# Rounding and splitting of the output weights in `prepare`: the semaphores between the Activation and Vector engines

A Trainium2 kernel in raw Bass, reviewed for correctness before it was run.

## The reference

~~~python
import math
import jax, jax.numpy as jnp
from jax import lax
import numpy as np
D_MODEL = 1024
BATCH = 1
SEQ = 2048
DEPTH = 1
N_MEM = 256
GLA_HEADS = 4
GLA_DK = D_MODEL // 16
GLA_DV = D_MODEL // 8
GLA_RANK = 16
GLA_GATE_NORM = 16.0
GLA_CHUNK = 64
SB_HEADS = 4
SB_DH = D_MODEL // 16
SB_BLOCK = 128
SB_GROUPS = 8
MEM_HEADS = 4
MEM_DH = D_MODEL // 16
GLA_QK_W = GLA_HEADS * GLA_DK
GLA_V_W = GLA_HEADS * GLA_DV
SB_W = SB_HEADS * SB_DH
MEM_W = MEM_HEADS * MEM_DH
D_MIX = GLA_V_W + SB_W + MEM_W
SPLIT_NAMES = ("gla_q", "gla_k", "gla_v", "gla_gate", "gla_alpha",
               "sb_q", "sb_k", "sb_v", "sb_gate", "mem_q", "mem_gate")
SPLIT_SIZES = (GLA_QK_W, GLA_QK_W, GLA_V_W, GLA_V_W, GLA_RANK,
               SB_W, SB_W, SB_W, SB_W, MEM_W, MEM_W)
D_IN = 3088
ALPHA = (2.0 * DEPTH) ** 0.25
BETA = (8.0 * DEPTH) ** -0.25
LN_EPS = 1e-5
RMS_EPS = 1e-6
kernel_name = "gla_stickbreaking_memxattn_deepnorm_hybrid"
def _split_cols(proj):
    parts, off = [], 0
    for n in SPLIT_SIZES:
        parts.append(proj[..., off:off + n])
        off += n
    return parts
def _layer_norm(x, g, b):
    xf = x.astype(jnp.float32)
    mu = jnp.mean(xf, axis=-1, keepdims=True)
    var = jnp.mean(jnp.square(xf - mu), axis=-1, keepdims=True)
    return ((xf - mu) * lax.rsqrt(var + LN_EPS) * g + b).astype(x.dtype)
def _gla(q, k, v, log_a):
    B, T, H, dk = q.shape
    dv = v.shape[-1]
    n = T // GLA_CHUNK
    def to_chunks(t):
        return t.astype(jnp.float32).reshape(B, n, GLA_CHUNK, H, t.shape[-1]).transpose(1, 0, 3, 2, 4)
    qc = to_chunks(q) * (dk ** -0.5)
    kc, vc, gc = to_chunks(k), to_chunks(v), to_chunks(log_a)
    causal = jnp.asarray(np.tril(np.ones((GLA_CHUNK, GLA_CHUNK), dtype=bool)))
    def step(S, inp):
        qb, kb, vb, gb = inp
        G = jnp.cumsum(gb, axis=2)
        o_inter = jnp.einsum('bhck,bhkv->bhcv', qb * jnp.exp(G), S)
        diff = G[:, :, :, None, :] - G[:, :, None, :, :]
        decay = jnp.exp(jnp.where(causal[None, None, :, :, None], diff, -jnp.inf))
        A = jnp.einsum('bhik,bhjk,bhijk->bhij', qb, kb, decay)
        o_intra = jnp.einsum('bhij,bhjv->bhiv', A, vb)
        G_last = G[:, :, -1]
        k_dec = kb * jnp.exp(G_last[:, :, None, :] - G)
        S = jnp.exp(G_last)[..., None] * S + jnp.einsum('bhck,bhcv->bhkv', k_dec, vb)
        return S, o_inter + o_intra
    S0 = jnp.zeros((B, H, dk, dv), jnp.float32)
    _, o = lax.scan(step, S0, (qc, kc, vc, gc))
    return o.transpose(1, 0, 3, 2, 4).reshape(B, T, H, dv)
def _stick_breaking(q, k, v):
    B, T, H, d = q.shape
    nq = T // SB_BLOCK
    n_groups = math.gcd(nq, SB_GROUPS)
    gs = nq // n_groups
    qf = (q.astype(jnp.float32) * (d ** -0.5)).transpose(0, 2, 1, 3)
    kt = k.astype(jnp.float32).transpose(0, 2, 1, 3)
    vt = v.astype(jnp.float32).transpose(0, 2, 1, 3)
    tri_in = jnp.asarray(np.tril(np.ones((SB_BLOCK, SB_BLOCK), np.float32), -1))
    outs = []
    for g in range(n_groups):
        nb = (g + 1) * gs
        L = nb * SB_BLOCK
        k_g, v_g = kt[:, :, :L], vt[:, :, :L]
        tri_blk = jnp.asarray(np.tril(np.ones((nb, nb), np.float32), -1))
        key_pos = jnp.arange(L)
        q_g = qf[:, :, g * gs * SB_BLOCK:(g + 1) * gs * SB_BLOCK].reshape(
            B, H, gs, SB_BLOCK, d).transpose(2, 0, 1, 3, 4)
        starts = (g * gs + jnp.arange(gs, dtype=jnp.int32)) * SB_BLOCK
        def block(args, k_g=k_g, v_g=v_g, tri_blk=tri_blk, key_pos=key_pos, nb=nb, L=L):
            qblk, start = args
            z = jnp.einsum('bhqd,bhkd->bhqk', qblk, k_g)
            q_pos = start + jnp.arange(SB_BLOCK)
            mask = key_pos[None, :] < q_pos[:, None]
            lsn = jax.nn.log_sigmoid(-z)
            lf = jnp.where(mask, lsn, 0.0).reshape(B, H, SB_BLOCK, nb, SB_BLOCK)
            within = jnp.einsum('bhqnk,kj->bhqnj', lf, tri_in)
            across = jnp.einsum('bhqn,nm->bhqm', jnp.sum(lf, axis=-1), tri_blk)
            rest = (within + across[..., None]).reshape(B, H, SB_BLOCK, L)
            w = jnp.exp(jnp.where(mask, z + lsn + rest, -jnp.inf))
            return jnp.einsum('bhqk,bhkd->bhqd', w, v_g)
        o = lax.map(block, (q_g, starts))
        outs.append(o.transpose(1, 2, 0, 3, 4).reshape(B, H, gs * SB_BLOCK, d))
    o = jnp.concatenate(outs, axis=2)
    return o.transpose(0, 2, 1, 3).reshape(B, T, H * d)
def _mem_attn(q, mem, w_mkv):
    B, T, _ = q.shape
    kv = mem @ w_mkv
    km = kv[..., :MEM_W].reshape(B, N_MEM, MEM_HEADS, MEM_DH)
    vm = kv[..., MEM_W:].reshape(B, N_MEM, MEM_HEADS, MEM_DH)
    qh = q.reshape(B, T, MEM_HEADS, MEM_DH)
    s = jnp.einsum('bthd,bmhd->bhtm', qh, km).astype(jnp.float32) * (MEM_DH ** -0.5)
    p = jax.nn.softmax(s, axis=-1)
    o = jnp.einsum('bhtm,bmhd->bthd', p, vm.astype(jnp.float32))
    return o.reshape(B, T, MEM_W)
def _layer(x, mem, w_in, w_a2, b_a, gla_nw, w_mkv, w_out, ln_g, ln_b):
    B, T, _ = x.shape
    proj = x @ w_in
    gq, gk, gv, gg, ga, sq, sk, sv, sg, mq, mg = _split_cols(proj)
    log_a = jax.nn.log_sigmoid((ga @ w_a2 + b_a).astype(jnp.float32)) / GLA_GATE_NORM
    o_gla = _gla(gq.reshape(B, T, GLA_HEADS, GLA_DK), gk.reshape(B, T, GLA_HEADS, GLA_DK),
                 gv.reshape(B, T, GLA_HEADS, GLA_DV), log_a.reshape(B, T, GLA_HEADS, GLA_DK))
    o_gla = o_gla * lax.rsqrt(jnp.mean(jnp.square(o_gla), axis=-1, keepdims=True) + RMS_EPS) * gla_nw
    o_gla = o_gla.reshape(B, T, GLA_V_W)
    o_sb = _stick_breaking(sq.reshape(B, T, SB_HEADS, SB_DH), sk.reshape(B, T, SB_HEADS, SB_DH),
                           sv.reshape(B, T, SB_HEADS, SB_DH))
    o_mem = _mem_attn(mq, mem, w_mkv)
    mix = jnp.concatenate([o_gla * jax.nn.silu(gg.astype(jnp.float32)),
                           o_sb * jax.nn.silu(sg.astype(jnp.float32)),
                           o_mem * jax.nn.silu(mg.astype(jnp.float32))], axis=-1).astype(x.dtype)
    y = mix @ w_out
    return _layer_norm(ALPHA * x + y, ln_g, ln_b)
def setup_inputs(seed: int = 0) -> dict:
    key = jax.random.key(seed)
    ks = jax.random.split(key, 10)
    x = jax.random.normal(ks[0], (BATCH, SEQ, D_MODEL), jnp.float32)
    mem = jax.random.normal(ks[1], (BATCH, N_MEM, D_MODEL), jnp.float32)
    col_scale = np.full((D_IN,), D_MODEL ** -0.5, np.float32)
    off = 0
    for name, n in zip(SPLIT_NAMES, SPLIT_SIZES):
        if name in ("gla_v", "sb_v"):
            col_scale[off:off + n] *= BETA
        off += n
    w_in = jax.random.normal(ks[2], (DEPTH, D_MODEL, D_IN), jnp.float32) * jnp.asarray(col_scale)
    w_alpha2 = jax.random.normal(ks[3], (DEPTH, GLA_RANK, GLA_QK_W), jnp.float32) * GLA_RANK ** -0.5
    b_alpha = 0.1 * jax.random.normal(ks[4], (DEPTH, GLA_QK_W), jnp.float32)
    gla_norm_w = 1.0 + 0.02 * jax.random.normal(ks[5], (DEPTH, GLA_DV), jnp.float32)
    mkv_scale = np.concatenate([np.full((MEM_W,), D_MODEL ** -0.5, np.float32),
                                np.full((MEM_W,), D_MODEL ** -0.5 * BETA, np.float32)])
    w_mem_kv = jax.random.normal(ks[6], (DEPTH, D_MODEL, 2 * MEM_W), jnp.float32) * jnp.asarray(mkv_scale)
    w_out = jax.random.normal(ks[7], (DEPTH, D_MIX, D_MODEL), jnp.float32) * (D_MIX ** -0.5 * BETA)
    ln_g = 1.0 + 0.02 * jax.random.normal(ks[8], (DEPTH, D_MODEL), jnp.float32)
    ln_b = 0.02 * jax.random.normal(ks[9], (DEPTH, D_MODEL), jnp.float32)
    return {"x": x, "mem": mem, "w_in": w_in, "w_alpha2": w_alpha2, "b_alpha": b_alpha,
            "gla_norm_w": gla_norm_w, "w_mem_kv": w_mem_kv, "w_out": w_out,
            "ln_g": ln_g, "ln_b": ln_b}
def reference(x, mem, w_in, w_alpha2, b_alpha, gla_norm_w, w_mem_kv, w_out, ln_g, ln_b):
    for l in range(DEPTH):
        x = _layer(x, mem, w_in[l], w_alpha2[l], b_alpha[l], gla_norm_w[l], w_mem_kv[l],
                   w_out[l], ln_g[l], ln_b[l])
    return x
_drawn_inputs = setup_inputs
def setup_inputs(seed=0):
    import zlib
    import numpy as np
    out = dict(_drawn_inputs(seed))
    spreads = {}
    factors = {'mem': 6.657,
     'b_alpha': 6.255,
     'gla_norm_w': 43.02,
     'w_mem_kv': 5.744,
     'ln_g': 8.984,
     'ln_b': 8.555}
    for name, (base, spread) in spreads.items():
        noise = np.random.default_rng([zlib.crc32(name.encode()), seed]).standard_normal(out[name].shape)
        drawn = base * np.exp(spread * noise) if base else spread * noise
        out[name] = __import__('jax').numpy.asarray(drawn.astype(out[name].dtype))
    for name, factor in factors.items():
        out[name] = (out[name] * factor).astype(out[name].dtype)
    return out
~~~

## The kernel before

This version failed with a semaphore race:

~~~text
SemaphoreRace: Activation (I-7830) increments semaphore 166:wo_rounded from 4 to 5 and is not ordered after DVE (I-7863)'s wait for it >= 2, which can be met by DVE (I-7861) (incremented it to 2) and also by this update: on hardware the wait may pass after either.
~~~

Parts that the change does not touch are left out, as marked.

~~~python
import concourse.bass as bass
from concourse import mybir
from concourse.alu_op_type import AluOpType as ALU
from contextlib import ExitStack
F32 = mybir.dt.float32
F32R = mybir.dt.float32r
I32 = mybir.dt.int32
ACT = mybir.ActivationFunctionType
AX = mybir.AxisListType
ds = bass.ds
P = 128
T = 2048
D = 1024
KC = D // P
NT = T // P
BANK = 512
N_MEM = 256
GLA_H, DK, DV, RANK = 4, 64, 128, 16
SB_H, DH = 4, 64
MEM_H = 4
SCALE = DH ** -0.5
ALPHA = 2.0 ** 0.25
LN_EPS, RMS_EPS = 1e-5, 1e-6
GQ, GK, GV, GG, GA = 0, 256, 512, 1024, 1536
SQ, SK, SV, SG, MQ, MG = 1552, 1808, 2064, 2320, 2576, 2832
D_IN = 3088
HW = SB_H * DH
SIGMOID_SET, EXP_LN_SET = 2, 6
FIRST_COLS = [SQ, SQ + P, SK, SK + P, GV, GV + P, GV + 2 * P, GV + 3 * P, SV, SV + P]
GATES = [SG, SG + P, MG, MG + P]
REST_COLS = [c for h in range(SB_H) for c in (GQ + h * P, GG + h * P, GATES[h])] + [MQ, MQ + P, GA]
def make_identity(nc, ident):
    with ExitStack() as ctx:
        zeroed = ctx.enter_context(nc.semaphore("ident_zeroed"))
        made = ctx.enter_context(nc.semaphore("ident_made"))
# ... lines 36 to 43 left out
UNIT = 3 * KC
def w_columns(w_in, col):
    return w_in[0].rearrange("(k p) c -> p k c", p=P)[:, :, col:col + P]
def passes(w, x_hi, x_lo):
    w_hi, w_lo = w
    return [(k, wp, xp) for k in range(KC) for wp, xp in ((w_hi, x_hi), (w_hi, x_lo), (w_lo, x_hi))]
def turn_x(nc, x, w_in, cols, w_raw, w_first, w_next, x_hi, x_lo, qk_hi, qk_lo, ident):
    XS, US = 4, 4
    PAIR = 2 * P
    with ExitStack() as ctx:
        sb = lambda n, s, d=F32: ctx.enter_context(nc.sbuf_tensor(n, s, d))
        sem = lambda n: ctx.enter_context(nc.semaphore(n))
# ... lines 56 to 58 left out
        xt = ctx.enter_context(nc.psum_tensor("xt", [P, 2, D], F32))
        qa = ctx.enter_context(nc.psum_tensor("qa", [P, US, BANK], F32))
# ... lines 61 to 86 left out
        def _(sp):
# ... lines 88 to 91 left out
            for s in range(2):
                sp.dma_start(w_raw[s][:, :, :], w_columns(w_in, cols[s])).then_inc(w_loaded[s], 16)
            load_x(2)
            load_x(3)
# ... lines 96 to 105 left out
            for s in range(2):
                sp.dma_start(w_raw[s][:, :, :], w_columns(w_in, cols[2 + s])).then_inc(w_loaded[s], 16)
            for s in range(2, XS):
                reload(NT // XS - 2, s)
# ... lines 110 to 128 left out
        def _(act):
            for s in range(2):
                act.sem_inc(q_stored[s], 32)
            def tile(t, s, n):
                act.wait_ge(x_turned, t + 1)
                nc.scalar.activation(x_hi[:, :, ds(t * P, P)], xt[:, s % 2].rearrange("p (k t) -> p k t", t=P),
                                     ACT.Copy).then_inc(x_rounded, 1)
                if isinstance(t, int) and t == 1:
                    for g in range(2):
                        act.wait_ge(w_loaded[g], 16)
                        nc.scalar.activation(w_first[0][:, g], w_raw[g][:, :, :], ACT.Copy).then_inc(w_rounded, 1)
            def pair(j, parity):
                act.wait_ge(q_stored[parity], (j - parity) * 16 + 32)
                for g in range(2):
                    act.wait_ge(q_ready, j * 2 + (g + 1))
                    nc.scalar.activation(q_hi_out[:, 2 * parity + g, :], qa[:, 2 * parity + g, 0:PAIR],
                                         ACT.Copy).then_inc(q_rounded, 1)
                act.wait_ge(q_out, j * 2 + (US + 2))
                for parts, out in ((q_hi_out, qk_hi), (q_lo_out, qk_lo)):
# ... lines 148 to 153 left out
        def _(pool):
            for g in range(2):
                pool.wait_ge(w_loaded[g], 32)
                nc.gpsimd.tensor_copy(w_next[0][:, g], w_raw[g][:, :, :]).then_inc(next_rounded, 1)
        @block.vector
        def _(dve):
            dve.sem_inc(x_split, 2)
            dve.sem_inc(q_out, US)
            def tile(t, s, n):
# ... lines 163 to 165 left out
                if isinstance(t, int) and t == 1:
                    for g in range(2):
                        dve.wait_ge(w_rounded, g + 1)
                        nc.vector.tensor_tensor(w_first[1][:, g], w_raw[g][:, :, :], w_first[0][:, g].bitcast(F32),
                                                ALU.subtract).then_inc(w_split, 1)
            def pair(j, parity):
# ... lines 172 to 176 left out
            for g in range(2):
                dve.wait_ge(next_rounded, g + 1)
                nc.vector.tensor_tensor(w_next[1][:, g], w_raw[g][:, :, :], w_next[0][:, g].bitcast(F32), ALU.subtract)
def project_first(nc, w_in, cols, w_raw, w_pairs, x_hi, x_lo, qk_hi, qk_lo, v_nat, v_hi, v_lo):
    K_ROUNDS, V_ROUNDS = 1, 2
    ROUNDS = K_ROUNDS + V_ROUNDS + 1
    NU, NC = 8, T // BANK
    assert len(cols) == 2 * ROUNDS + 2
    SB_V = (K_ROUNDS + V_ROUNDS) * NU
    in_parts = list(range(K_ROUNDS * NU)) + list(range(SB_V, SB_V + NU))
    with ExitStack() as ctx:
        sb = lambda n, s, d=F32: ctx.enter_context(nc.sbuf_tensor(n, s, d))
        sem = lambda n: ctx.enter_context(nc.semaphore(n))
# ... lines 190 to 192 left out
        acc = ctx.enter_context(nc.psum_tensor("acc", [P, NU, BANK], F32))
# ... lines 194 to 203 left out
        def _(sp):
            for g in range(2, len(cols)):
                if g >= 4:
                    sp.wait_ge(w_split, g - 3)
                sp.dma_start(w_raw[g % 2][:, :, :], w_columns(w_in, cols[g])).then_inc(w_loaded[g % 2], 16)
        @block.gpsimd
        def _(pool):
            for g in range(2, len(cols)):
                r = g // 2
                pool.wait_ge(w_loaded[g % 2], r * 16)
                if r >= 2:
                    pool.wait_ge(acc_ready, (r - 1) * NU)
                nc.gpsimd.tensor_copy(w_pairs[r % 2][0][:, g % 2], w_raw[g % 2][:, :, :]).then_inc(w_rounded, 1)
        @block.tensor
        def _(pe):
# ... lines 219 to 240 left out
        def _(act):
# ... lines 242 to 244 left out
            def in_two(n):
                u = in_parts[n]
                act.wait_ge(acc_ready, u + 1)
                act.wait_ge(parts_stored[n % 2], (n // 2 + 1) * 32)
                nc.scalar.activation(hi_out[:, n % 2, :], acc[:, u % NU, :], ACT.Copy).then_inc(hi_done, 1)
                act.wait_ge(evacuated, NU + u + 1)
                for parts, k_out, v_out_ in ((hi_out, qk_hi, v_hi), (lo_out, qk_lo, v_lo)):
# ... lines 252 to 272 left out
        def _(dve):
            dve.sem_inc(evacuated, NU)
            def split_weights(g):
                r = g // 2
                dve.wait_ge(w_rounded, g - 1)
                nc.vector.tensor_tensor(w_pairs[r % 2][1][:, g % 2], w_raw[g % 2][:, :, :],
                                        w_pairs[r % 2][0][:, g % 2].bitcast(F32), ALU.subtract).then_inc(w_split, 1)
            split_weights(2)
# ... lines 281 to 293 left out
def stick_and_project(nc, w_in, cols, w_raw, w, x_hi, x_lo, qk_hi, qk_lo, v_hi, v_lo, projT, mq_hi, mq_lo, sbT, ident):
    PIECE = BANK
# ... lines 296 to 302 left out
    NP = len(pieces)
    last_piece = {p[0]: n for n, p in enumerate(pieces)}
    first_piece = {p[0]: n for n, p in reversed(list(enumerate(pieces)))}
    NC = T // BANK
    PER_HEAD = 3
    NU = PER_HEAD * NC
    TAIL = len(cols) - SB_H * PER_HEAD
    AB = 3
    OPENING = 3 * UNIT
    BESIDE = NP - 2
# ... lines 313 to 316 left out
    OT = 2
    assert NP % 4 == 0 and (2 * NU) % AB == 0 and NU % 2 == 0 and OPENING <= NC * UNIT
    LOADS = 6 * 16
    def is_gate(u):
        return u // NC > 0
    with ExitStack() as ctx:
        sb = lambda n, s, d=F32: ctx.enter_context(nc.sbuf_tensor(n, s, d))
        sem = lambda n: ctx.enter_context(nc.semaphore(n))
# ... lines 325 to 335 left out
        acc = ctx.enter_context(nc.psum_tensor("unit_acc", [P, AB, BANK], F32))
        zs = ctx.enter_context(nc.psum_tensor("zs", [P, 2, PIECE], F32))
        tb = ctx.enter_context(nc.psum_tensor("tb", [P, 2, BANK], F32))
        ob = ctx.enter_context(nc.psum_tensor("ob", [P, 2, P], F32))
# ... lines 340 to 374 left out
        def _(sp):
# ... lines 376 to 390 left out
            def load_weights(g):
                if g < len(cols):
                    sp.wait_ge(w_split, g)
                    sp.dma_start(w_raw[:, :, :], w_columns(w_in, cols[g])).then_inc(w_loaded, 16)
            def store_unit(u):
                g, c = u // NC, u % NC
# ... lines 397 to 451 left out
        def _(act):
# ... lines 453 to 455 left out
            def head(h, parity):
# ... lines 457 to 470 left out
                def round_wT(p):
# ... lines 472 to 474 left out
                    nc.scalar.activation(wT[:, p % 2, 0:n, 0, :], tb[:, p % 2, 0:n * P].rearrange("p (k q) -> p k q", q=P),
                                         ACT.Copy).then_inc(wt_rounded, 1)
                def round_weights(u):
                    g = parity * PER_HEAD + u // NC + 2
                    act.wait_ge(w_loaded, (h - parity) * (PER_HEAD * 16) + (g - 1) * 16)
                    act.wait_ge(acc_ready, h * NU + (u + 1 + AB))
                    nc.scalar.activation(w[0][:, g % 2], w_raw[:, :, :], ACT.Copy).then_inc(w_rounded, 1)
                sigmoids(0)
                sigmoids(1)
# ... lines 484 to 492 left out
            for u in range(SB_H * NU, len(cols) * NC):
                if u in mq_units:
                    act.wait_ge(acc_ready, u + 1 + AB)
                    act.wait_ge(stored[u % 2], (u // 2 + 1) * 16)
                    nc.scalar.activation(staged[:, u % 2, :].bitcast(F32R), acc[:, u % AB, :], ACT.Copy).then_inc(mq_rounded, 1)
                if u == (SB_H * PER_HEAD + 1) * NC - 1:
                    act.wait_ge(w_loaded, (len(cols) - 2) * 16)
                    act.wait_ge(acc_ready, u + 1 + AB)
                    nc.scalar.activation(w[0][:, 0, :, 0:RANK], w_raw[:, :, 0:RANK], ACT.Copy).then_inc(w_rounded, 1)
        @block.vector
        def _(dve):
# ... lines 504 to 510 left out
            def head(h, parity):
# ... lines 512 to 537 left out
                def split_weights(u):
                    s = slot(parity, u)
                    dve.wait_ge(w_rounded, h * PER_HEAD + (u // NC + 1))
                    nc.vector.tensor_tensor(w[1][:, s], w_raw[:, :, :], w[0][:, s].bitcast(F32),
                                            ALU.subtract).then_inc(w_split, 1)
                def finish(i):
# ... lines 544 to 571 left out
            for u in range(SB_H * NU, len(cols) * NC):
# ... lines 573 to 583 left out
                if u == (SB_H * PER_HEAD + 1) * NC - 1:
                    dve.wait_ge(w_rounded, SB_H * PER_HEAD + 1)
                    nc.vector.tensor_tensor(w[0][:, 0, :, RANK:2 * RANK], w_raw[:, :, 0:RANK], w[0][:, 0, :, 0:RANK].bitcast(F32),
                                            ALU.subtract).then_inc(w_split, 1)
        @block.tensor
# ... lines 589 to 602 left out
                                           start=(i == 0), stop=(i == UNIT - 1))
                    if i == UNIT - 1:
                        ins.then_inc(acc_ready, 1)
            def head(h, parity):
                def scores(p):
                    i, first, end, _ = pieces[p]
                    if p == first_piece[PIECE // P]:
                        pe.wait_ge(qk_loaded[1], h * LOADS + LOADS)
                    pe.wait_ge(sig_done, h * NP + (p + 1))
                    out, q = zs[:, p % 2, 0:end - first], q_both[:, i * P:(i + 1) * P]
                    nc.tensor.matmul(out, q, k_hi[:, first:end], start=True, stop=False)
                    nc.tensor.matmul(out, q, k_lo[:, first:end], start=False, stop=True).then_inc(z_ready, 1)
                def transpose(p):
                    i, first, end, _ = pieces[p]
                    pe.wait_ge(w_done, h * NP + (2 + p + 1))
                    pe.wait_ge(wt_done, h * NP + (p + 1))
                    for j in range((end - first) // P):
                        last = nc.tensor.transpose(tb[:, p % 2, j * P:(j + 1) * P],
                                                   prod[:, p % 2, 1 + j * P:1 + (j + 1) * P], ident[:])
                    last.then_inc(w_turned, 1)
                def product(p):
                    i, first, end, _ = pieces[p]
                    pe.wait_ge(wt_done, h * NP + (2 + p + 1))
                    if p == first_piece[i]:
                        pe.wait_ge(o_done, h * NT + (i + 1))
                    n = (end - first) // P
                    for j in range(n):
                        last = nc.tensor.matmul(ob[:, :, :], v_both[:, first // P + j, :, :],
                                                wT[:, p % 2, j, :, :], start=(p == first_piece[i] and j == 0),
                                                stop=(p == last_piece[i] and j == n - 1))
                    last.then_inc(av_done, 1)
                products(h, parity, 0, OPENING)
                pe.wait_ge(qk_loaded[0], h * LOADS + LOADS)
                scores(0)
                scores(1)
                pe.wait_ge(v_loaded, h * 32 + 32)
                for p in range(NP):
                    if p + 2 < NP:
                        scores(p + 2)
                    products(h, parity, products_before(p), products_before(p + 1))
                    transpose(p)
                    if p:
                        product(p - 1)
                product(NP - 1)
            heads(pe, head)
            products(0, 0, SB_H * NU * UNIT, (len(cols) - 1) * NC * UNIT)
            pe.wait_ge(w_split, len(cols))
            for c in range(NC):
                u = (len(cols) - 1) * NC + c
                pe.wait_ge(evacuated, u + 1)
                for k in range(KC):
                    for xp in (x_hi, x_lo):
                        last = nc.tensor.matmul(acc[:, u % AB, :], w[0][:, 0, k, :], xp[:, k, c * BANK:(c + 1) * BANK],
                                                start=(k == 0 and xp is x_hi), stop=(k == KC - 1 and xp is x_lo))
                last.then_inc(acc_ready, 1)
LEVELS = [64, 32, 16, 8, 4, 2, 1]
NL = len(LEVELS)
PAIRS = GLA_H // 2
W = PAIRS * P
MB = N_MEM // P
def prepare(nc, projT, mem, w_kv, w_alpha2, b_alpha, w_out, gsum, qk, fac, km_hi, km_lo, vm, w_hi, w_lo, level_mask, eye, ident):
    LA_C = BANK
    NLA = T // LA_C
    NL_OUT = PAIRS * NLA
    RS = 4
    with ExitStack() as ctx:
        sb = lambda n, s, d=F32: ctx.enter_context(nc.sbuf_tensor(n, s, d))
        sem = lambda n: ctx.enter_context(nc.semaphore(n))
        low = sb("low", [2 * RANK, T])
        w2 = sb("w2", [2 * RANK, GLA_H * DK])
        b2 = sb("b2", [P, PAIRS])
        logit = sb("logit", [P, PAIRS, T])
        soft = sb("soft", [P, PAIRS, T])
        within = sb("within", [P, T // 2])
        mem_in = sb("mem_in", [P, MB, D])
        memT = sb("memT", [P, KC, N_MEM])
        w_sb = sb("w_sb", [P, 2, KC, HW])
        w_raw = sb("wo_raw", [P, RS, D])
        ps = ctx.enter_context(nc.psum_tensor("pre_ps", [P, 8, BANK], F32))
        low_loaded, mem_loaded = sem("low_loaded"), sem("mem_loaded")
        wkv_loaded = [sem(f"wkv_loaded{n}") for n in range(2)]
        wo_loaded = [sem(f"wo_loaded{s}") for s in range(RS)]
        wo_rounded, wo_split = sem("wo_rounded"), sem("wo_split")
        logit_ready, logit_out = sem("logit_ready"), sem("logit_out")
        soft_step, log_done, dve_step, pool_step = sem("soft_step"), sem("log_done"), sem("pre_dve"), sem("pre_pool")
        summed, first_g, first_diffs, first_abs = sem("summed"), sem("first_g"), sem("first_diffs"), sem("first_abs")
        memT_ps, memT_done, kv_ps = sem("memT_ps"), sem("memT_done"), sem("kv_ps")
        km_done, km_copied, first_qk_loaded = sem("km_done"), sem("km_copied"), sem("first_qk_loaded")
        block = ctx.enter_context(nc.Block())
        @block.sync
        def _(sp):
            sp.dma_start(low[:, :], projT[GA:GA + 2 * RANK, :]).then_inc(low_loaded, 16)
            for part in range(2):
                sp.dma_start(w2[part * RANK:(part + 1) * RANK, :], w_alpha2[0]).then_inc(low_loaded, 16)
            with nc.allow_non_contiguous_dma(reason="256 biases, once"):
                sp.dma_start(b2[:, :], b_alpha[0].rearrange("(a p) -> p a", p=P)).then_inc(low_loaded, 16)
            sp.dma_start(mem_in[:, :, :], mem[0].rearrange("(b p) d -> p b d", p=P)).then_inc(mem_loaded, 16)
            def load_w_out(k):
                if k >= RS:
                    sp.wait_ge(wo_split, k - RS + 1)
                sp.dma_start(w_raw[:, k % RS], w_out[0, k * P:(k + 1) * P, :]).then_inc(wo_loaded[k % RS], 16)
            for n in range(2):
                for k in range(2 * n, 2 * n + 2):
                    load_w_out(k)
                sp.dma_start(w_sb[:, n], w_kv[0].rearrange("(k p) c -> p k c", p=P)[:, :, n * HW:(n + 1) * HW]
                             ).then_inc(wkv_loaded[n], 16)
            for k in range(4, KC):
                load_w_out(k)
            load_keys_queries(sp, projT, qk, 0, 0, first_qk_loaded)
            sp.wait_ge(km_done, 4)
            for km in (km_hi, km_lo):
                for half in range(2):
                    rows, other = slice(half * DH, (half + 1) * DH), slice((1 - half) * DH, (2 - half) * DH)
                    sp.dma_start(km[other, half::2, :].bitcast(F32), km[rows, half::2, :].bitcast(F32)).then_inc(km_copied, 16)
            sp.wait_ge(km_copied, 64)
            sp.wait_ge(first_qk_loaded, 32)
        @block.gpsimd
        def _(pool):
            nc.gpsimd.memset(level_mask[:, :, :], 1.0).then_inc(pool_step, 1)
            pool.wait_ge(pool_step, 1)
            for l, c in enumerate(LEVELS):
                for n, (base, sign) in enumerate(((0, 1), (c - 1, -1))):
                    view = level_mask[:, l, :].rearrange("p (h b r) -> p h b r", h=GLA_H, r=c)
                    nc.gpsimd.affine_select(out=view, in_=view, compare_op=ALU.is_ge, fill=0.0, base=base,
                                            pattern=[[0, GLA_H], [-2 * c * sign, P // (2 * c)], [0, c]],
                                            channel_multiplier=sign).then_inc(pool_step, 1)
                    pool.wait_ge(pool_step, 2 + 2 * l + n)
            pool.wait_ge(first_g, 1)
            subtract_references(nc, fac).then_inc(first_diffs, 1)
        @block.tensor
        def _(pe):
            pe.wait_ge(low_loaded, 64)
            for n in range(NL_OUT):
                a, c = n // NLA, n % NLA
                if n >= 2:
                    pe.wait_ge(logit_out, n - 1)
                nc.tensor.matmul(ps[:, n % 2, :], w2[:, a * P:(a + 1) * P], low[:, c * LA_C:(c + 1) * LA_C],
                                 start=True, stop=True).then_inc(logit_ready, 1)
            pe.wait_ge(mem_loaded, 16)
            for b in range(MB):
                for k in range(KC):
                    last = nc.tensor.transpose(ps[:, 2 + 2 * b + k // 4, k % 4 * P:(k % 4 + 1) * P],
                                               mem_in[:, b, k * P:(k + 1) * P], ident[:])
                last.then_inc(memT_ps, 1)
            pe.wait_ge(memT_done, MB)
            pe.wait_ge(wkv_loaded[0], 16)
            for a in range(2):
                for k in range(KC):
                    last = nc.tensor.matmul(ps[:, 6 + a, 0:N_MEM], w_sb[:, 0, k, a * P:(a + 1) * P], memT[:, k, :],
                                            start=(k == 0), stop=(k == KC - 1))
            last.then_inc(kv_ps, 1)
            pe.wait_ge(wkv_loaded[1], 16)
            for b in range(MB):
                for k in range(KC):
                    last = nc.tensor.matmul(ps[:, 2 + b, 0:HW], memT[:, k, b * P:(b + 1) * P], w_sb[:, 1, k, :],
                                            start=(k == 0), stop=(k == KC - 1))
            last.then_inc(kv_ps, 1)
        @block.scalar
        def _(act):
            for n in range(NL_OUT):
                a, c = n // NLA, n % NLA
                cols = slice(c * LA_C, (c + 1) * LA_C)
                act.wait_ge(logit_ready, n + 1)
                nc.scalar.activation(logit[:, a, cols], ps[:, n % 2, :], ACT.Identity, bias=b2[:, a:a + 1])
                nc.scalar.activation(soft[:, a, cols], ps[:, n % 2, :], ACT.Abs, bias=b2[:, a:a + 1]).then_inc(logit_out, 1)
                if c == NLA - 1:
                    act.wait_ge(logit_out, n + 1)
                    nc.scalar.activation(soft[:, a, :], soft[:, a, :], ACT.Exp, scale=-1.0).then_inc(soft_step, 1)
            act.wait_ge(soft_step, PAIRS)
            for a in range(PAIRS):
                nc.scalar.activation(soft[:, a, :], soft[:, a, :], ACT.Ln, bias=1.0).then_inc(log_done, 1)
            def round_w_out(k):
                act.wait_ge(wo_loaded[k % RS], (k // RS + 1) * 16)
                nc.scalar.activation(w_hi[:, k, :], w_raw[:, k % RS, :], ACT.Copy).then_inc(wo_rounded, 1)
            for k in range(KC // 2, KC - 2):
                round_w_out(k)
            act.wait_ge(summed, 2 * PAIRS)
            copy_g(nc, fac, gsum, 0).then_inc(first_g, 1)
            for k in range(KC - 2, KC):
                round_w_out(k)
            act.wait_ge(first_diffs, 1)
            nc.scalar.activation(fac[:, :, :], fac[:, :, :], ACT.Abs).then_inc(first_abs, 1)
            act.wait_ge(first_abs, 1)
            nc.scalar.activation(fac[:, :, :], fac[:, :, :], ACT.Exp, scale=-1.0)
        @block.vector
        def _(dve):
            nc.vector.memset(within[:, :], 1.0).then_inc(dve_step, 1)
            for h in range(GLA_H):
                nc.vector.tensor_copy(eye[:, h * P:(h + 1) * P], ident[:, :])
            dve.wait_ge(dve_step, 1)
            nc.vector.memset(within[:, :].rearrange("p (n c) -> p n c", c=P)[:, :, 0:1], 0.0).then_inc(dve_step, 1)
            for b in range(MB):
                dve.wait_ge(memT_ps, b + 1)
                nc.vector.tensor_copy(memT[:, :, b * P:(b + 1) * P], ps[:, 2 + 2 * b:4 + 2 * b, :].rearrange(
                    "p b (k t) -> p (b k) t", t=P)).then_inc(memT_done, 1)
            def split_w_out(k):
                dve.wait_ge(wo_rounded, k + 1)
                nc.vector.tensor_tensor(w_lo[:, k, :], w_raw[:, k % RS, :], w_hi[:, k, :].bitcast(F32),
                                        ALU.subtract).then_inc(wo_split, 1)
            for k in range(KC // 2):
                dve.wait_ge(wo_loaded[k % RS], (k // RS + 1) * 16)
                nc.vector.tensor_copy(w_hi[:, k, :], w_raw[:, k % RS, :]).then_inc(wo_rounded, 1)
                split_w_out(k)
            for a in range(PAIRS):
                dve.wait_ge(log_done, a + 1)
                nc.vector.scalar_tensor_tensor(soft[:, a, :], logit[:, a, :], 0.0, soft[:, a, :], ALU.min,
                                               ALU.subtract).then_inc(dve_step, 1)
                dve.wait_ge(dve_step, 3 + a)
                for half in range(2):
                    cols = slice(half * T // 2, (half + 1) * T // 2)
                    nc.vector.tensor_tensor_scan(gsum[:, a, cols], within[:, :], soft[:, a, cols], 0.0, ALU.mult, ALU.add
                                                 ).then_inc(summed, 1)
            dve.wait_ge(kv_ps, 1)
            halves = [(slice(half * DH, (half + 1) * DH), half) for half in range(2)]
            for rows, half in halves:
                nc.vector.tensor_copy(km_hi[rows, half::2, :], ps[rows, 6:8, 0:N_MEM]).then_inc(km_done, 1)
            dve.wait_ge(km_done, 2)
            for rows, half in halves:
                nc.vector.tensor_tensor(km_lo[rows, half::2, :], ps[rows, 6:8, 0:N_MEM], km_hi[rows, half::2, :].bitcast(F32),
                                        ALU.subtract).then_inc(km_done, 1)
            for k in range(KC // 2, KC):
                split_w_out(k)
            dve.wait_ge(kv_ps, 2)
            nc.vector.tensor_copy(vm[:, :, :], ps[:, 2:4, 0:HW])
NF = NL + 2
TO_END, FROM_START = NL, NL + 1
def tile_rows(projT, row, n, t):
    return projT[row:row + n * P, ds(t * P, P)].rearrange("(c p) t -> p c t", p=P)
def load_keys_queries(sp, projT, qk, s, t, loaded):
    for at, row in ((0, GK), (W, GQ)):
        sp.dma_start(qk[:, s, at:at + W].rearrange("p (a t) -> p a t", t=P), tile_rows(projT, row, PAIRS, t)
                     ).then_inc(loaded, 16)
def copy_g(nc, fac, gsum, t):
    return nc.scalar.activation(fac[:, FROM_START, :].rearrange("p (a t) -> p a t", t=P),
                                gsum[:, :, ds(t * P, P)], ACT.Copy, scale=1.0 / 16.0)
def subtract_references(nc, fac):
    g = fac[:, FROM_START, :]
    for l, c in enumerate(LEVELS):
        gm = g.rearrange("p (n h c) -> p n h c", h=2, c=c)[:, :, 0:1, c - 1:c].rearrange("p n a b -> p n (a b)")
        view = lambda ap: ap.rearrange("p (n c) -> p n c", c=2 * c)
        nc.gpsimd.tensor_tensor(view(fac[:, l, :]), view(g), gm.to_broadcast([P, W // (2 * c), 2 * c]), ALU.subtract)
    view = lambda ap: ap.rearrange("p (n c) -> p n c", c=P)
    return nc.gpsimd.tensor_tensor(view(fac[:, TO_END, :]), view(g), view(g)[:, :, P - 1:P].to_broadcast([P, PAIRS, P]),
                                   ALU.subtract)
def done(n, back=0):
    return n + (3 - back)
def mix_and_project(nc, x, sbT, projT, v_nat, mq_hi, mq_lo, gla_nw, ln_g, ln_b, gsum, qk, fac, km_hi, km_lo, vm, w_hi, w_lo, level_mask, eye, ident, out):
    LAST = NT - 1
    with ExitStack() as ctx:
        sb = lambda n, s, d=F32: ctx.enter_context(nc.sbuf_tensor(n, s, d))
        sems = []
        def sem(name):
            sems.append(ctx.enter_context(nc.semaphore(name)))
            return sems[-1]
        v_sb = sb("gv_sb", [P, 2, GLA_H * DV])
        m = sb("m", [P, 2, NF, W])
        spread = sb("spread", [P, NL, PAIRS, 2, P // 2])
        end_decay = sb("end_decay", [P, 2, PAIRS])
        kd = sb("kd", [P, W])
        att = sb("att", [P, GLA_H, P])
        state = sb("state", [P, 2, PAIRS, DV])
        square_sum = sb("square_sum", [P, GLA_H])
        rms = sb("rms", [P, GLA_H])
        newton = sb("newton", [P, 2, 2 * GLA_H])
        mq = sb("mq", [P, MEM_H, P], F32R)
        top = sb("top", [P, MEM_H])
        probs = sb("probs", [P, MEM_H, N_MEM])
        total = sb("total", [P, MEM_H])
        inverse = sb("inverse", [P, MEM_H])
        probsT = sb("probsT", [P, MEM_H * MB, P])
        mixed = sb("mixed", [P, (GLA_H + 2) * P])
        sb_parts = sb("sb_parts", [P, 2, 2, P])
        nw = sb("nw", [P, 1])
        ln_w = sb("ln_w", [P, D])
        ln_c = sb("ln_c", [P, D])
        eps = sb("eps", [P, 2])
        gate = sb("gate", [P, KC, P])
        x_sb = sb("x_sb", [P, D])
        gated = sb("gated", [P, KC, P])
        g_hi = sb("g_hi", [P, 2, KC, P], F32R)
        g_lo = sb("g_lo", [P, 2, KC, P], F32R)
        y = sb("y", [P, 2, D])
        stats = sb("stats", [P, 2, 2, 6])
        mean_var = sb("mean_var", [P, 2, 2])
        rstd = sb("rstd", [P, 2])
        bank = ctx.enter_context(nc.psum_tensor("bank", [P, 8, BANK], F32))
# ... lines 889 to 895 left out
        qk_loaded = [ctx.enter_context(nc.semaphore(f"qk_loaded{s}")) for s in range(2)]
        v_loaded = [ctx.enter_context(nc.semaphore(f"gv_loaded{s}")) for s in range(2)]
        mq_loaded, gate_loaded, x_loaded, sb_loaded = (
            ctx.enter_context(nc.semaphore(n)) for n in ("mq_loaded", "gate_loaded", "xr_loaded", "sb_loaded"))
        out_stored = [ctx.enter_context(nc.semaphore(f"out_stored{s}")) for s in range(2)]
# ... lines 901 to 920 left out
        overlaid = ctx.enter_context(nc.semaphore("overlaid"))
        refined = [ctx.enter_context(nc.semaphore(n)) for n in ("rms_refined", "dev_refined")]
# ... lines 923 to 1030 left out
        def _(act):
# ... lines 1032 to 1043 left out
            def take_natural(t):
                act.wait_ge(turned, done(t))
                act.wait_ge(st_ready, done(t, 1))
                nc.scalar.activation(kd[:, :], kd_ps, ACT.Copy).then_inc(natural, 1)
            def root_mean_square(t):
                act.wait_ge(o_ready, done(t))
# ... lines 1050 to 1068 left out
            def copy_probs(t):
                act.wait_ge(pt_ready, done(t))
                act.wait_ge(mo_ready, done(t, 1))
                for b in range(2):
                    nc.scalar.activation(probsT[:, 4 * b:4 * b + 4, :], bank[:, 2 + b, :].rearrange("p (j t) -> p j t", t=P),
                                         ACT.Copy).then_inc(pt_done[b], 1)
            def round_gated(t, s, back):
                act.wait_ge(gated_done, done(t, back))
                act.wait_ge(sb_gated, done(t, back))
                act.wait_ge(y_ready[1], done(t, back + 2))
                nc.scalar.activation(g_hi[:, s, :, :], gated[:, :, :], ACT.Copy).then_inc(hi_done, 1)
            def deviation(t, s, back):
                act.wait_ge(aggregated, done(t, back))
# ... lines 1082 to 1088 left out
            def spread_queries(t, s):
                act.wait_ge(m_done, done(t))
                for n, levels in ((1, (4, 5, 6)), (0, (0, 1, 2, 3))):
                    for b in (2, 3) if n else (0, 1):
                        act.wait_ge(lev_ready[b], done(t, 1))
                    for l in levels:
                        c = LEVELS[l]
                        for half in range(2):
                            rows = slice(half * DK, (half + 1) * DK)
                            last = nc.scalar.activation(
                                spread[rows, l, :, half, :].rearrange("p a (b r) -> p a b r", r=c),
                                m[rows, s, l, :].rearrange("p (a b u r) -> p a b u r", a=PAIRS, u=2, r=c)[:, :, :, 1, :], ACT.Copy)
                    last.then_inc(spread_done[n], 1)
            act.wait_ge(consts_set, 4)
# ... lines 1103 to 1303 left out
        def _(pe):
# ... lines 1305 to 1387 left out
            def project(t, s, back, c, first, end):
# ... lines 1389 to 1392 left out
                for i in range(first, end):
                    k, (g, w) = i // 3, ((g_hi, w_hi), (g_hi, w_lo), (g_lo, w_hi))[i % 3]
                    last = nc.tensor.matmul(bank[:, Y0 + c, :], g[:, s, k, :], w[:, k, c * BANK:(c + 1) * BANK],
                                            start=(i == 0), stop=(i == 3 * KC - 1))
# ... lines 1397 to 1438 left out
def last_stage(nc, x, mem, w_alpha2, b_alpha, gla_norm_w, w_mem_kv, w_out, ln_g, ln_b, sbT, projT, v_nat, mq_hi, mq_lo, ident, out):
    with ExitStack() as ctx:
        sb = lambda n, s, d=F32: ctx.enter_context(nc.sbuf_tensor(n, s, d))
# ... lines 1442 to 1446 left out
        vm = sb("vm", [P, MB, HW])
        w_hi = sb("wo_hi", [P, KC, D], F32R)
        w_lo = sb("wo_lo", [P, KC, D], F32R)
        level_mask = sb("level_mask", [P, NL, GLA_H * P // 2])
        eye = sb("eye", [P, GLA_H * P])
        prepare(nc, projT, mem, w_mem_kv, w_alpha2, b_alpha, w_out, gsum, qk, fac, km_hi, km_lo, vm, w_hi, w_lo, level_mask, eye, ident)
        mix_and_project(nc, x, sbT, projT, v_nat, mq_hi, mq_lo, gla_norm_w, ln_g, ln_b, gsum, qk, fac, km_hi, km_lo, vm, w_hi, w_lo, level_mask, eye, ident, out)
def project_and_stick(nc, x, w_in, projT, qk_hi, qk_lo, v_nat, v_hi, v_lo, mq_hi, mq_lo, sbT, ident):
    with ExitStack() as ctx:
        sb = lambda c, n, s, d=F32: c.enter_context(nc.sbuf_tensor(n, s, d))
# ... lines 1457 to 1461 left out
        with ExitStack() as first:
            w_b = pair(first, "w_b")
            w_raw = (raw_a, sb(first, "raw_b", [P, KC, P]))
            turn_x(nc, x, w_in, FIRST_COLS[:4], w_raw, w_b, w_a, x_hi, x_lo, qk_hi, qk_lo, ident)
            project_first(nc, w_in, FIRST_COLS[2:] + REST_COLS[:2], w_raw, (w_a, w_b), x_hi, x_lo, qk_hi, qk_lo, v_nat, v_hi, v_lo)
        stick_and_project(nc, w_in, REST_COLS, raw_a, w_a, x_hi, x_lo, qk_hi, qk_lo, v_hi, v_lo, projT, mq_hi, mq_lo, sbT, ident)
def hybrid_layer(nc, x, mem, w_in, w_alpha2, b_alpha, gla_norm_w, w_mem_kv, w_out, ln_g, ln_b, out):
    projT = nc.dram_tensor("projT", (D_IN, T), F32).ap()
    qk_hi = nc.dram_tensor("qk_hi", (2 * HW, T), F32).ap()
    qk_lo = nc.dram_tensor("qk_lo", (2 * HW, T), F32).ap()
    v_nat = nc.dram_tensor("v_nat", (T, GLA_H * DV), F32).ap()
    v_hi = nc.dram_tensor("v_hi", (T, HW), F32).ap()
    v_lo = nc.dram_tensor("v_lo", (T, HW), F32).ap()
    mq_hi = nc.dram_tensor("mq_hi", (HW, T), F32).ap()
    mq_lo = nc.dram_tensor("mq_lo", (HW, T), F32).ap()
    sbT = nc.dram_tensor("sbT", (2, HW, T), F32).ap()
    with ExitStack() as ctx:
        ident = ctx.enter_context(nc.sbuf_tensor("ident", [P, P], F32))
# ... lines 1480 to 1482 left out
INPUTS = ["x", "mem", "w_in", "w_alpha2", "b_alpha", "gla_norm_w", "w_mem_kv", "w_out", "ln_g", "ln_b"]
def kernel(**inputs):
# ... lines 1485 to 1489 left out
    for name in INPUTS:
        a = np.ascontiguousarray(inputs[name])
        arrays[f"in_{name}"] = a
        args.append(nc.dram_tensor(f"in_{name}", a.shape, mybir.dt.from_np(a.dtype), kind="ExternalInput").ap())
    out = nc.dram_tensor("out", (1, T, D), F32, kind="ExternalOutput").ap()
# ... lines 1495 to 1498 left out
~~~

## The change

`prepare` splits each of the eight 128-row slices of `w_out` into a rounded part `w_hi` and a remainder `w_lo`. The Vector engine rounds slices 0 to 3, the Activation engine rounds slices 4 to 7, and the Vector engine computes all the remainders. The change gives each rounding engine its own semaphore, `wo_rounded[0]` for the first half and `wo_rounded[1]` for the rest. `split_w_out` then waits on the semaphore of the engine that rounded its slice, with a count that starts again at one for each half.

~~~diff
--- before.py
+++ after.py
@@ -681,9 +681,10 @@
         ps = ctx.enter_context(nc.psum_tensor("pre_ps", [P, 8, BANK], F32))
         low_loaded, mem_loaded = sem("low_loaded"), sem("mem_loaded")
         wkv_loaded = [sem(f"wkv_loaded{n}") for n in range(2)]
         wo_loaded = [sem(f"wo_loaded{s}") for s in range(RS)]
-        wo_rounded, wo_split = sem("wo_rounded"), sem("wo_split")
+        wo_rounded = [sem("wo_rounded_first"), sem("wo_rounded_rest")]
+        wo_split = sem("wo_split")
         logit_ready, logit_out = sem("logit_ready"), sem("logit_out")
         soft_step, log_done, dve_step, pool_step = sem("soft_step"), sem("log_done"), sem("pre_dve"), sem("pre_pool")
         summed, first_g, first_diffs, first_abs = sem("summed"), sem("first_g"), sem("first_diffs"), sem("first_abs")
         memT_ps, memT_done, kv_ps = sem("memT_ps"), sem("memT_done"), sem("kv_ps")
@@ -772,9 +773,9 @@
             for a in range(PAIRS):
                 nc.scalar.activation(soft[:, a, :], soft[:, a, :], ACT.Ln, bias=1.0).then_inc(log_done, 1)
             def round_w_out(k):
                 act.wait_ge(wo_loaded[k % RS], (k // RS + 1) * 16)
-                nc.scalar.activation(w_hi[:, k, :], w_raw[:, k % RS, :], ACT.Copy).then_inc(wo_rounded, 1)
+                nc.scalar.activation(w_hi[:, k, :], w_raw[:, k % RS, :], ACT.Copy).then_inc(wo_rounded[1], 1)
             for k in range(KC // 2, KC - 2):
                 round_w_out(k)
             act.wait_ge(summed, 2 * PAIRS)
             copy_g(nc, fac, gsum, 0).then_inc(first_g, 1)
@@ -795,14 +796,14 @@
                 dve.wait_ge(memT_ps, b + 1)
                 nc.vector.tensor_copy(memT[:, :, b * P:(b + 1) * P], ps[:, 2 + 2 * b:4 + 2 * b, :].rearrange(
                     "p b (k t) -> p (b k) t", t=P)).then_inc(memT_done, 1)
             def split_w_out(k):
-                dve.wait_ge(wo_rounded, k + 1)
+                dve.wait_ge(wo_rounded[k // (KC // 2)], k % (KC // 2) + 1)
                 nc.vector.tensor_tensor(w_lo[:, k, :], w_raw[:, k % RS, :], w_hi[:, k, :].bitcast(F32),
                                         ALU.subtract).then_inc(wo_split, 1)
             for k in range(KC // 2):
                 dve.wait_ge(wo_loaded[k % RS], (k // RS + 1) * 16)
-                nc.vector.tensor_copy(w_hi[:, k, :], w_raw[:, k % RS, :]).then_inc(wo_rounded, 1)
+                nc.vector.tensor_copy(w_hi[:, k, :], w_raw[:, k % RS, :]).then_inc(wo_rounded[0], 1)
                 split_w_out(k)
             for a in range(PAIRS):
                 dve.wait_ge(log_done, a + 1)
                 nc.vector.scalar_tensor_tensor(soft[:, a, :], logit[:, a, :], 0.0, soft[:, a, :], ALU.min,
~~~

## The check

The check is the build for the chip, then a run in the instruction-level simulator with its race detector on. The run must end, and the outputs must be finite and agree with the reference within bounds. The ways it can end:

A. it passes
B. a data race: two accesses to the same memory (SBUF, PSUM or DRAM) that nothing orders, a PSUM bank conflict among them
C. a semaphore race: a wait that different increments can meet, or an increment or clear that is not ordered with a wait and can change what the wait sees
D. deadlock or hang: instructions wait on each other for ever, whether the build finds the cycle, the simulator stops, or the run times out
E. NaN or inf turns up in an output or on the way
F. wrong values: finite, but they differ from the reference by more than the check allows
G. a read of memory that was never written or still holds another tile's data, or an access out of bounds
H. the build refuses the kernel: no space, an operand or instruction that the hardware rules do not allow, or a check of the builder such as low-precision accumulation
I. the chip stops the program with an error

## The review, before the run

**Old fault.** One semaphore had two incrementing engines. Activation's first round, k = 4, waits for `wo_loaded[0]` at 32. That load waits only for `wo_split >= 1`, so it is ordered after slice 0 alone. Its increment could therefore stand in for the Vector engine's own increment in the wait for 2, as the message says.

**`wo_rounded[0]`.** It is incremented only by the Vector `tensor_copy` for k = 0..3. The wait index is `k // (KC // 2)` = 0 and the count is `k % 4 + 1` = 1, 2, 3, 4. Each wait directly follows its own increment, so it is met by one increment only. It also covers the same-engine read of `w_hi`, which the Trainium skill's VectorE page says program order does not make safe.

**`wo_rounded[1]`.** It is incremented only in `round_w_out`: k = 4, 5 before `act.wait_ge(summed, 2 * PAIRS)` and k = 6, 7 after it, giving 1 to 4 in slice order. The Vector waits for k = 4..7 ask for 1, 2, 3, 4. All other uses of the old name in `prepare` are converted, so no list is passed where a semaphore is expected.

**`wo_loaded[s]`.** The first load brings 16 and the second 32. The second is issued after `sp.wait_ge(wo_split, k - RS + 1)`, that is `s + 1`. Split s follows the Vector wait for 16 on that slot, so the increment to 32 cannot meet that wait early. Activation asks for 32, the full total of both loads.

**`w_raw` slots.** Load k + 4 overwrites slot k only after split k. The Vector copy of slice k precedes that split on the same engine. Splits 4 to 7 do not wait on the load themselves, but they wait on Activation's round, which did. No slice 8 exists, so slots are not overwritten again.

**`wo_split`.** Only the Vector engine increments it. SP waits for 1..4, all supplied by the first-half loop.

**Deadlock.**
- The Vector engine waits for `memT_ps`, which needs `logit_out` from Activation and `mem_loaded`; neither needs the weight split.
- It then does slices 0 to 3, which releases SP's loads 4 to 7.
- Activation's rounds 4 and 5 need only loads 4 and 5. Its `summed >= 4` comes from the Vector scans, which need `log_done`, incremented before round 4.
- Rounds 6 and 7 need loads 6 and 7, already free. Vector splits 4 to 7 come after the scans and find their counts. No cycle.

**Other counters in the block.** `dve_step` reaches 2 from the memsets, then 3 and 4, against waits for `3 + a`. `km_done` reaches 4, `km_copied` 64, `first_qk_loaded` 32 and `kv_ps` 2, all matching their waits. Each compute counter has one incrementing engine.

**PSUM.** Logits use banks 0 and 1, with PE held by `logit_out >= n - 1`. Memory transposes use banks 2 to 5, of which 2 and 3 are reused for `vm` after `memT_done >= MB`. Keys use 6 and 7. The Vector read of 6:8 can overlap PE writing 2 and 3, but the banks differ, so the collision described on the skill's PSUM page does not arise.

**Build and numerics.** The change adds one semaphore: the old one was number 166 and 17 follow it in this function, well below 256. No tensor or operand changes. `tensor_copy` into an F32R tile is already used for `km_hi`, and the previous version built and ran past those copies. The arithmetic is the same: `w_lo = w_raw - w_hi`.

**Least trusted place.** The earlier run stopped at Activation's round of slice 4, so `mix_and_project` was not exercised in that run and much of it is not shown. Another ordering fault there would be the likeliest surprise. Nothing in the shown code points to one, and the change reaches it only through `w_hi` and `w_lo`, which are complete when the block ends.

Chances: A 0.87, B 0.03, C 0.05, D 0.01, E 0.01, F 0.01, G 0.01, H 0.01, I 0.00

Forecast: A

## The result

The version passed the check.

## Why

The change removes the one fault that the earlier run reported, and the passing run shows that no second one stopped the check.

**What the earlier run decided.** In the old code every split waited with `dve.wait_ge(wo_rounded, k + 1)`, so the wait for 2 belonged to slice 1. The message shows Activation raising the count from 4 to 5. The four earlier increments are the Vector copies of slices 0 to 3, so the fifth is Activation's first round, slice 4. In that run the count had already passed 2 when Activation incremented, but nothing forced that order. Of the weight semaphores, Activation waited only for the second load of slot 0, and SP issued that load after `sp.wait_ge(wo_split, k - RS + 1)`, which is 1. Split 0 alone could release Activation, whose increment could then stand in for the copy of slice 1.

**One incrementer for each semaphore.** Now only `then_inc(wo_rounded[0], 1)` on the Vector engine and `then_inc(wo_rounded[1], 1)` on Activation remain. The wait `dve.wait_ge(wo_rounded[k // (KC // 2)], k % (KC // 2) + 1)` asks for 1 to 4 on each. Activation rounds slices 4, 5, 6, 7 in that order, so count n on the second semaphore means slice 3 + n is written.

Two small slips would break this (both not run):
- With the old count `k + 1` kept on the second semaphore, split 4 would wait for 5 on a semaphore that ends at 4, a hang.
- With index 0 used for all slices, the waits of splits 4 to 7 would already be met by the Vector engine's own copies. The reads of `w_hi` would then be unordered with Activation's writes, a data race.

**The `w_raw` slots.** Slots are reused once. Load k + 4 overwrites slot k after split k, the last reader of slice k. Activation asks for `(k // RS + 1) * 16` = 32, the sum of both loads. With 16 (not run), the first load would satisfy it and the old slice could be rounded.

**The cross-engine order.** Activation has rounds 4 and 5, then `act.wait_ge(summed, 2 * PAIRS)`, then rounds 6 and 7. The Vector engine has the scans that increment `summed`, and only later `for k in range(KC // 2, KC): split_w_out(k)`. The scans need `log_done`, which Activation increments before round 4, so the chain runs one way. Moving that Vector loop ahead of the scans (not run) would close a cycle: Activation before round 6 would wait for the scans, and the Vector engine at split 6 would wait for round 6.

**The values.** The change moves no instruction and alters no tensor operand. `w_lo` is still computed from the same `w_raw` and `w_hi`.

**Not settled.** The pass does not show how close the outputs came to the bounds, nor whether time was gained or lost. It also does not say which of the unshown waits in `mix_and_project` would be delicate under a further change.

## On a chip

The pass leaves open whether Activation's `ACT.Copy` and the Vector engine's `tensor_copy` round to F32R on the chip as they do in the simulator, and whether the result stays within bounds there. It also leaves open the timing. Nothing shown gives a run on a chip; the ordering argument itself rests on the waits in the code and on each engine's program order, and does not depend on timing.

## The review in hindsight

The forecast was right. The deciding step was to list the incrementers of each half: "It is incremented only by the Vector `tensor_copy` for k = 0..3" and "k = 4, 5 before `act.wait_ge(summed, 2 * PAIRS)` and k = 6, 7 after it". It then matched the restarted counts 1 to 4 against them. Explaining the old fault first, with the load gated on `wo_split >= 1`, made it clear what the new semaphores had to exclude.

One support was weaker than stated. The review says "the previous version built and ran past those copies" right after naming `km_hi`. The message's value of 4 proves that the four Vector copies into `w_hi` had run. The `km_hi` copies stand later, behind the scans and `dve.wait_ge(kv_ps, 1)`, and no line of the message shows that they had executed. The conclusion did not need them, because the `w_hi` copies are themselves `tensor_copy` into an F32R tile.

Keeping some chance for a fault in `mix_and_project` was sound, since the earlier message says nothing about its ordering.

## What to carry to other kernels

When two engines increment one semaphore, a count says how many increments happened, not whose. Check whether a wait for n can be met by the other engine's early increment, even if the simulated order looked harmless. After splitting such a semaphore by incrementer, check three things together: the index the waiter picks, the count restarting for each semaphore, and the order in which that engine issues its increments.
